# Phase 1 to phase 2 handover: PE runs ahead of the barrier, the gate row moves earlier, and set-up memsets and a store change engines

A Trainium2 kernel in raw Bass, reviewed for correctness before it was run.

## The reference

~~~python
import math
import jax, jax.numpy as jnp
from jax import lax
import numpy as np
D_MODEL = 1024
BATCH = 1
SEQ = 1024
DEPTH = 1
CHUNK = 64
EPS = 1e-6
SB_HEADS = 8
SB_HEAD_DIM = 64
SB_WIDTH = SB_HEADS * SB_HEAD_DIM
SB_BLOCK = 128
DN_HEADS = 4
DN_HEAD_DIM = 128
DN_WIDTH = DN_HEADS * DN_HEAD_DIM
CONV_WIDTH = 4
DN_CHUNK = CHUNK
ADA_SCALE = 0.3
IN_SIZES = [SB_WIDTH] * 4 + [DN_WIDTH] * 4 + [DN_HEADS] * 2 + [D_MODEL] * 2
IN_COLS = sum(IN_SIZES)
IN_SPLITS = [int(s) for s in np.cumsum(IN_SIZES)[:-1]]
kernel_name = "hybrid_stickbreak_gated_deltanet_block"
def rms_norm(x, g):
    xf = x.astype(jnp.float32)
    y = xf * lax.rsqrt(jnp.mean(xf * xf, axis=-1, keepdims=True) + EPS)
    return (y * g.astype(jnp.float32)).astype(x.dtype)
def l2_norm(x):
    xf = x.astype(jnp.float32)
    return xf * lax.rsqrt(jnp.sum(xf * xf, axis=-1, keepdims=True) + EPS)
def to_heads(t, n, d):
    b, s, _ = t.shape
    return t.reshape(b, s, n, d).transpose(0, 2, 1, 3)
def from_heads(t):
    b, h, s, d = t.shape
    return t.transpose(0, 2, 1, 3).reshape(b, s, h * d)
def stick_breaking_attention(q, k, v):
    S = q.shape[2]
    scale = 1.0 / math.sqrt(SB_HEAD_DIM)
    outs = []
    for start in range(0, S, SB_BLOCK):
        end = start + SB_BLOCK
        qb = q[:, :, start:end].astype(jnp.float32)
        kb = k[:, :, :end].astype(jnp.float32)
        vb = v[:, :, :end].astype(jnp.float32)
        z = jnp.einsum('bhqd,bhkd->bhqk', qb, kb) * scale
        q_pos = start + jnp.arange(SB_BLOCK)
        k_pos = jnp.arange(end)
        valid = k_pos[None, :] < q_pos[:, None]
        log_keep = jnp.where(valid, jax.nn.log_sigmoid(-z), 0.0)
        later = lax.cumsum(log_keep, axis=3, reverse=True) - log_keep
        w = jnp.where(valid, jnp.exp(jax.nn.log_sigmoid(z) + later), 0.0)
        outs.append(jnp.einsum('bhqk,bhkd->bhqd', w, vb))
    return jnp.concatenate(outs, axis=2).astype(v.dtype)
def causal_short_conv(x, w):
    K, C = w.shape
    out = lax.conv_general_dilated(x, w[:, None, :], window_strides=(1,), padding=[(K - 1, 0)],
                                   dimension_numbers=('NWC', 'WIO', 'NWC'), feature_group_count=C)
    return jax.nn.silu(out)
def gated_delta_rule(q, k, v, beta, g):
    B, H, S, Dk = q.shape
    Dv = v.shape[-1]
    C = DN_CHUNK
    N = S // C
    f32 = jnp.float32
    q = q.astype(f32) * (Dk ** -0.5)
    k, v, beta, g = k.astype(f32), v.astype(f32), beta.astype(f32), g.astype(f32)
    q, k, v = (t.reshape(B, H, N, C, t.shape[-1]) for t in (q, k, v))
    beta = beta.reshape(B, H, N, C)
    g = jnp.cumsum(g.reshape(B, H, N, C), axis=-1)
    tril = jnp.tril(jnp.ones((C, C), dtype=bool))
    strict = jnp.tril(jnp.ones((C, C), dtype=bool), -1)
    decay = jnp.exp(jnp.where(tril, g[..., :, None] - g[..., None, :], -jnp.inf))
    k_beta = k * beta[..., None]
    v_beta = v * beta[..., None]
    m = jnp.where(strict, jnp.einsum('bhnid,bhnjd->bhnij', k_beta, k) * decay, 0.0)
    u = lax.linalg.triangular_solve(m, v_beta, left_side=True, lower=True, unit_diagonal=True)
    w = lax.linalg.triangular_solve(m, k_beta * jnp.exp(g)[..., None], left_side=True,
                                    lower=True, unit_diagonal=True)
    intra = jnp.where(tril, jnp.einsum('bhnid,bhnjd->bhnij', q, k) * decay, 0.0)
    xs = tuple(jnp.moveaxis(t, 2, 0) for t in (q, k, u, w, g, intra))
    def step(state, inp):
        qc, kc, uc, wc, gc, ac = inp
        v_new = uc - jnp.einsum('bhcd,bhde->bhce', wc, state)
        o = (jnp.einsum('bhcd,bhde->bhce', qc * jnp.exp(gc)[..., None], state)
             + jnp.einsum('bhij,bhje->bhie', ac, v_new))
        g_last = gc[..., -1]
        state = (state * jnp.exp(g_last)[..., None, None]
                 + jnp.einsum('bhcd,bhce->bhde', kc * jnp.exp(g_last[..., None] - gc)[..., None], v_new))
        return state, o
    _, o = lax.scan(step, jnp.zeros((B, H, Dk, Dv), f32), xs)
    return jnp.moveaxis(o, 0, 2).reshape(B, H, S, Dv)
def hybrid_layer(x, c, ada_w, ada_b, norm_g, w_in, sb_q_g, sb_k_g, conv_w, dn_a_log,
                 dn_dt_bias, dn_norm_g, w_branch_sb, w_branch_dn, w_out):
    B, S, _ = x.shape
    mod = jax.nn.silu(c) @ ada_w + ada_b
    shift, scale, gate = jnp.split(mod, 3, axis=-1)
    h = rms_norm(x, norm_g) * (1.0 + scale[:, None]) + shift[:, None]
    p = h @ w_in
    (sb_q, sb_k, sb_v, sb_z, dn_q, dn_k, dn_v, dn_z, dn_b, dn_a,
     merge_sb, merge_dn) = jnp.split(p, IN_SPLITS, axis=-1)
    qa = rms_norm(to_heads(sb_q, SB_HEADS, SB_HEAD_DIM), sb_q_g)
    ka = rms_norm(to_heads(sb_k, SB_HEADS, SB_HEAD_DIM), sb_k_g)
    va = to_heads(sb_v, SB_HEADS, SB_HEAD_DIM)
    o_sb = from_heads(stick_breaking_attention(qa, ka, va)) * jax.nn.silu(sb_z)
    qkv = causal_short_conv(jnp.concatenate([dn_q, dn_k, dn_v], axis=-1), conv_w)
    qb, kb, vb = jnp.split(qkv, 3, axis=-1)
    qb = l2_norm(to_heads(qb, DN_HEADS, DN_HEAD_DIM))
    kb = l2_norm(to_heads(kb, DN_HEADS, DN_HEAD_DIM))
    vb = to_heads(vb, DN_HEADS, DN_HEAD_DIM)
    beta = jax.nn.sigmoid(dn_b.astype(jnp.float32)).transpose(0, 2, 1)
    log_decay = (-jnp.exp(dn_a_log.astype(jnp.float32))
                 * jax.nn.softplus(dn_a.astype(jnp.float32) + dn_dt_bias.astype(jnp.float32)))
    log_decay = log_decay.transpose(0, 2, 1)
    o_dn = gated_delta_rule(qb, kb, vb, beta, log_decay)
    o_dn = o_dn.transpose(0, 2, 1, 3)
    z_dn = dn_z.reshape(B, S, DN_HEADS, DN_HEAD_DIM).astype(jnp.float32)
    o_dn = (rms_norm(o_dn, dn_norm_g) * jax.nn.silu(z_dn)).reshape(B, S, DN_WIDTH).astype(x.dtype)
    y = (jax.nn.sigmoid(merge_sb) * (o_sb @ w_branch_sb)
         + jax.nn.sigmoid(merge_dn) * (o_dn @ w_branch_dn))
    out = y @ w_out
    return x + gate[:, None] * out
def setup_inputs(seed: int = 0) -> dict:
    key = jax.random.key(seed)
    ks = jax.random.split(key, 16)
    f32 = jnp.float32
    D = D_MODEL
    nrm = lambda k, shape, s: jax.random.normal(k, shape, f32) * s
    dt = jnp.exp(jax.random.uniform(ks[10], (DEPTH, DN_HEADS), f32, math.log(1e-3), math.log(1e-1)))
    return {
        "x": nrm(ks[0], (BATCH, SEQ, D), 1.0),
        "c": nrm(ks[1], (BATCH, D), 1.0),
        "ada_w": nrm(ks[2], (DEPTH, D, 3 * D), ADA_SCALE * D ** -0.5),
        "ada_b": nrm(ks[3], (DEPTH, 3 * D), 0.02),
        "norm_g": 1.0 + nrm(ks[4], (DEPTH, D), 0.02),
        "w_in": nrm(ks[5], (DEPTH, D, IN_COLS), D ** -0.5),
        "sb_q_g": 1.0 + nrm(ks[6], (DEPTH, SB_HEAD_DIM), 0.02),
        "sb_k_g": 1.0 + nrm(ks[7], (DEPTH, SB_HEAD_DIM), 0.02),
        "conv_w": nrm(ks[8], (DEPTH, CONV_WIDTH, 3 * DN_WIDTH), CONV_WIDTH ** -0.5),
        "dn_a_log": jnp.log(jax.random.uniform(ks[9], (DEPTH, DN_HEADS), f32, 1.0, 16.0)),
        "dn_dt_bias": dt + jnp.log(-jnp.expm1(-dt)),
        "dn_norm_g": 1.0 + nrm(ks[11], (DEPTH, DN_HEAD_DIM), 0.02),
        "w_branch_sb": nrm(ks[12], (DEPTH, SB_WIDTH, D), SB_WIDTH ** -0.5),
        "w_branch_dn": nrm(ks[13], (DEPTH, DN_WIDTH, D), DN_WIDTH ** -0.5),
        "w_out": nrm(ks[14], (DEPTH, D, D), D ** -0.5),
    }
def reference(x, c, ada_w, ada_b, norm_g, w_in, sb_q_g, sb_k_g, conv_w, dn_a_log,
              dn_dt_bias, dn_norm_g, w_branch_sb, w_branch_dn, w_out):
    for l in range(DEPTH):
        x = hybrid_layer(x, c, ada_w[l], ada_b[l], norm_g[l], w_in[l], sb_q_g[l], sb_k_g[l],
                         conv_w[l], dn_a_log[l], dn_dt_bias[l], dn_norm_g[l],
                         w_branch_sb[l], w_branch_dn[l], w_out[l])
    return x
_drawn_inputs = setup_inputs
def setup_inputs(seed=0):
    import zlib
    import numpy as np
    out = dict(_drawn_inputs(seed))
    spreads = {}
    factors = {'ada_b': 6.337,
     'norm_g': 8.0,
     'sb_q_g': 8.0,
     'sb_k_g': 8.0,
     'dn_a_log': 6.049,
     'dn_dt_bias': 2.745,
     'dn_norm_g': 8.0}
    for name, (base, spread) in spreads.items():
        noise = np.random.default_rng([zlib.crc32(name.encode()), seed]).standard_normal(out[name].shape)
        drawn = base * np.exp(spread * noise) if base else spread * noise
        out[name] = __import__('jax').numpy.asarray(drawn.astype(out[name].dtype))
    for name, factor in factors.items():
        out[name] = (out[name] * factor).astype(out[name].dtype)
    return out
~~~

## The kernel before

This version passed the check below.

Parts that the change does not touch are left out, as marked.

~~~python
from contextlib import ExitStack
import numpy as np
import concourse.bass as bass
from concourse import mybir
F32 = mybir.dt.float32
F32R = mybir.dt.float32r
ALU = mybir.AluOpType
ACT = mybir.ActivationFunctionType
X = mybir.AxisListType.X
P = 128
EPS = 1e-6
MASKED = -(2.0 ** 100)
EXP_MAX = 40.0
KB = 1024
def constants():
    a = np.arange(P)
    row, col = a[:, None], a[None, :]
    blocks = [
        row == col,
        np.ones((P, P)),
        row >= col,
        row < col,
# ... lines 23 to 28 left out
def hybrid_block(nc, x, c, ada_w, ada_b, norm_g, w_in, sb_q_g, sb_k_g, conv_w, dn_a_log, dn_dt_bias,
                 dn_norm_g, w_branch_sb, w_branch_dn, w_out, const, out, upto=99):
    _, S, D = x.shape
    ST, KT = S // P, D // P
    SBW, DNW = w_branch_sb.shape[1], w_branch_dn.shape[1]
    HD = sb_q_g.shape[1]
    SBH = SBW // HD
    DND = dn_norm_g.shape[1]
    DNH = DNW // DND
    TAPS = conv_w.shape[1]
    assert (S, D, HD, DND, TAPS) == (1024, 1024, 64, 128, 4) and SBW == DNW == 512
    PAIRS = SBH // 2
    CT = 3 * DNW // P
    ZT = SBW // P
    COL_SBZ = 3 * SBW
    COL_DN = 4 * SBW
    COL_DNZ = COL_DN + 3 * DNW
    COL_BA = COL_DNZ + DNW
    COL_MSB = COL_BA + 2 * DNH
    COL_MDN = COL_MSB + D
    ctx = ExitStack()
    with ctx:
        base = (nc.sbuf_base + 31) // 32 * 32
        size = (nc.sbuf_usable_end - base) // 32 * 32
        ctx.enter_context(nc.sbuf_tensor("arena", [P, size // 4], F32))
# ... lines 54 to 61 left out
        def sem(name):
            return ctx.enter_context(nc.semaphore(name))
        psum = ctx.enter_context(nc.psum_tensor("psum", [P, 8, 512], F32))
# ... lines 65 to 75 left out
        V_C, V_NG, V_AB, V_CW, V_DG = 0, KT, 2 * KT, 5 * KT, 5 * KT + TAPS * CT
# ... lines 77 to 82 left out
        REND = size
        WB = 2 * DNH
# ... lines 85 to 123 left out
        NC, NW = 4, 6
# ... lines 125 to 138 left out
        NB = ST * DNH
        zst = high("zst", [P, 2, 512])
        inv = low("inv", [P, NB, P])
        AT = low("AT", [P, ST] + W4[1:])
# ... lines 143 to 184 left out
        o_dram = nc.dram_tensor("o_scratch", (ZT, P, S), F32, kind="Internal").ap()
        v_dram = nc.dram_tensor("v_scratch", (1 + S, SBW), F32, kind="Internal").ap()
        m_dram = nc.dram_tensor("m_scratch", (P, NB, P), F32, kind="Internal").ap()
        i_dram = nc.dram_tensor("i_scratch", (2, P, 32, 32), F32, kind="Internal").ap()
        z_dram = nc.dram_tensor("z_scratch", (2 * ZT + 2 * KT, P, S), F32, kind="Internal").ap()
        phase_end = sem("phase_end")
        act_chain, dve_chain = sem("act_chain"), sem("dve_chain")
        chained = {}
        def link(eng, chain, ins):
            chained[chain.name] = chained.get(chain.name, 0) + 1
            ins.then_inc(chain, 1)
            eng.wait_ge(chain, chained[chain.name])
        def end_phase(eng, n):
            eng.drain().then_inc(phase_end, 1)
            eng.wait_ge(phase_end, 5 * n)
        def newton(dve, total, scale, eps, y, tmp, outp, factor=1.0):
            a, b = tmp
# ... lines 202 to 206 left out
        def three(out_, lh, ll, rh, rl, first, last):
            nc.tensor.matmul(out_, lh, rh, start=first, stop=False)
            nc.tensor.matmul(out_, lh, rl, start=False, stop=False)
            return nc.tensor.matmul(out_, ll, rh, start=False, stop=last)
        def cast(ap):
            return ap.bitcast(F32)
        par_in = sem("par_in")
        const_in = sem("const_in")
        x_in = [sem(f"x_in{i}") for i in range(ST // 2)]
        ada_in = [sem(f"ada_in{i}") for i in range(3)]
        par_t, par_ok = sem("par_t"), sem("par_ok")
        ec_ok = sem("ec_ok")
        y_ok, xn_ok, xt_mm = (sem(n) for n in ("y_ok", "xn_ok", "xt_mm"))
        mod_part, mod_mm, mod_ok, hf_ok = (sem(n) for n in ("mod_part", "mod_mm", "mod_ok", "hf_ok"))
        hlo_ok = sem("hlo_ok")
        w1_in = [sem(f"w1_in{i}") for i in range(2)]
        w1_hi, w1_lo, r_mm, r_ok = (sem(n) for n in ("w1_hi", "w1_lo", "r_mm", "r_ok"))
        par1_in = sem("par1_in")
        adag_in = [sem(f"adag_in{i}") for i in range(2)]
        gate_part, gacc_ok, gate_mm = sem("gate_part"), sem("gacc_ok"), sem("gate_mm")
        ss1_ok, y1_ok = sem("ss1_ok"), sem("y1_ok")
        const_v = const.rearrange("p (n q) -> p n q", q=P)
        w_v = w_in[0].rearrange("(t p) n -> p t n", p=P)
        ada_v = ada_w[0].rearrange("(t p) n -> p t n", p=P)
        x_v = x[0].rearrange("(t p) d -> p t d", p=P)
        out_v = out[0].rearrange("(t p) d -> p t d", p=P)
        NCH = 3 * SBW // 256
        FIRST = ST - 1
        def ada_of(kt):
            return ada[:, (kt + 1) % 3]
        def have_ada(eng, kt):
            eng.wait_ge(ada_in[kt % 3], 32 * (kt // 3 + 1))
        def sp_0(sp):
            def load_x(i):
                sp.dma_start(xrow[:, 2 * i:2 * i + 2, :], x_v[:, 2 * i:2 * i + 2, :]).then_inc(x_in[i], 16)
            load_x(0)
            sp.dma_start(ident[:], const_v[:, 0]).then_inc(const_in, 16)
            sp.dma_start(ones[:], const_v[:, 1]).then_inc(const_in, 16)
            for row0, n, src in (
                (V_C, KT, c[0].rearrange("(t p) -> t p", p=P)),
# ... lines 247 to 313 left out
        def act_0(act):
# ... lines 315 to 329 left out
            def keep_turned(half, kt):
                act.wait_ge(xt_mm, KT * half + kt + 1)
                nc.scalar.copy(hturn[:, kt, 512 * half:512 * half + 512], turned(half, kt)).then_inc(xt_ok, 1)
            def high_w():
                act.wait_ge(w1_in[0], 32)
                nc.scalar.copy(w1hi[:, :, 0:KT // 2, 0:256], w1raw[:, :, 0:KT // 2, 0:256]).then_inc(w1_hi, 1)
            def modulate(kt):
                act.wait_ge(mod_mm, kt + 1)
# ... lines 338 to 370 left out
        def dve_0(dve):
# ... lines 372 to 379 left out
            def low_h(kt):
                dve.wait_ge(hf_ok, kt + 1)
                nc.vector.tensor_tensor(hlo[:, kt], hst[:, kt % 2], cast(hhi[:, kt]), ALU.subtract).then_inc(hlo_ok, 1)
            def low_w(half):
                dve.wait_ge(w1_hi, half + 1)
# ... lines 385 to 420 left out
        def low_of(ch):
            return w1lo2[:] if ch == 2 else w1lo[:, ch % 2 if ch < 2 else (ch + 1) % 2 if ch < NCH - 1 else 0]
        def slot_free(eng, ch):
            if ch == 2:
                eng.wait_ge(hlo_ok, KT)
            else:
                eng.wait_ge(r_mm, ST if ch < NCH - 1 else 3 * ST)
        def high_1(dve, ch):
            dve.wait_ge(w1_in[ch % 2], 32 + 16 * (ch // 2 + (ch == NCH - 1)))
            slot_free(dve, ch)
            n = width_1(ch)
# ... lines 432 to 438 left out
        def low_2(dve):
            dve.wait_ge(w1_hi, 3)
            nc.vector.tensor_tensor(w1lo2[:], w1raw[:, 0, :, 0:256], cast(w1hi2[:]), ALU.subtract).then_inc(w1_lo, 1)
        def pool_0(pool):
            pass
        GG = D // P
        no_value = adab[32:33, 0:SBW]
        vd_out = sem("a_vd_out")
        def sp_1(sp):
            sp.dma_start(gain[:, 0], sb_q_g.to_broadcast([P, HD])).then_inc(par1_in, 16)
            sp.dma_start(gain[:, 1], sb_k_g.to_broadcast([P, HD])).then_inc(par1_in, 16)
            sp.dma_start(alog[:], dn_a_log.to_broadcast([P, DNH])).then_inc(par1_in, 16)
            sp.dma_start(dtb[:], dn_dt_bias.to_broadcast([P, DNH])).then_inc(par1_in, 16)
            for g in range(GG):
                if g == 0:
                    sp.wait_ge(sqx_ok, ST)
                if g >= 2:
                    sp.wait_ge(gate_part, g - 1)
                sp.dma_start(adag[:, g % 2], ada_v[:, :, 2 * D + P * g:2 * D + P * g + P]).then_inc(adag_in[g % 2], 16)
                if g in (3, 7):
                    load_w1(sp, 4 + g // 7)
            sp.wait_ge(par1_in, 64)
            sp.dma_start(adab[0:1, :], ada_b[:, 2 * D:3 * D]).then_inc(par1_in, 16)
            sp.wait_ge(w1_lo, NCH)
            sp.dma_start(v_dram[0:1], no_value).then_inc(vd_out, 16)
            sp.wait_ge(r_mm, (NCH - 2) * ST)
            load_w3(sp, 0)
        def first_chunks(pe):
# ... lines 467 to 477 left out
                pe.wait_ge(hlo_ok, kt + 1)
                for i in range(FIRST):
                    st = (i + 2) % FIRST
                    if kt == 0:
                        pe.wait_ge(xt_ok, min(KT + 2 + i, 2 * KT))
                    t = tile(st, kt)
                    if kt == KT - 1:
                        t.then_inc(r_mm, 1)
            pe.wait_ge(mod_ok, KT)
            for kt in range(KT):
                t = tile(FIRST, kt)
            t.then_inc(r_mm, 1)
        def pe_1(pe):
            first_chunks(pe)
            for ch in range(2, NCH):
                pe.wait_ge(w1_hi, ch + 1)
                pe.wait_ge(w1_lo, ch + 1)
                for st in range(ST):
                    n = (ch - 1) * ST + st
                    pe.wait_ge(r_ok, n - 2 if ch == 2 and st < 4 else n - 3)
                    for kt in range(KT):
                        w = [t[:, kt, 0:width_1(ch)] for t in (high_of(ch), low_of(ch))]
                        t = three(bank(n % 4)[:, 0:width_1(ch)], hhi[:, kt, P * st:P * st + P],
                                  hlo[:, kt, P * st:P * st + P], w[0], w[1], kt == 0, kt == KT - 1)
                    t.then_inc(r_mm, 1)
            pe.wait_ge(r_ok, ST)
            pe.wait_ge(gacc_ok, 1)
            pe.wait_ge(par1_in, 80)
            for half in range(2):
                nc.tensor.matmul(bank(5 + half), ones[:], gacc[:, 512 * half:512 * half + 512], start=True, stop=False)
                t = nc.tensor.matmul(bank(5 + half), ones[0:1, :], adab[0:1, 512 * half:512 * half + 512],
                                     start=False, stop=True)
            t.then_inc(gate_mm, 1)
        def act_1(act):
            for st in range(ST):
                act.wait_ge(r_mm, st + 1)
                t = (st + 2) % FIRST if st < FIRST else st
                nc.scalar.copy(rows[:, 0, t, :], bank(t)).then_inc(r_ok, 1)
            for n in range(ST, (NCH - 1) * ST):
                ch, st = n // ST + 1, n % ST
                act.wait_ge(r_mm, n + 1)
                if ch == NCH - 1:
                    nc.scalar.copy(ba[:, st, :], bank(n % 4)[:, 256:256 + WB])
                nc.scalar.copy(rows[:, ch // 2, st, 256 * (ch % 2):256 * (ch % 2) + 256],
                               bank(n % 4)[:, 0:256]).then_inc(r_ok, 1)
                if n in (2 * ST + 7, 4 * ST + 3):
                    act.wait_ge(ss1_ok, 1 if n < 4 * ST else 2)
                    link(act, act_chain, nc.scalar.activation(y1[:], ss1[:], ACT.Ln, bias=eps_ap[:, 0:1], scale=1.0 / HD))
                    nc.scalar.activation(y1[:], y1[:], ACT.Exp, scale=-0.5).then_inc(y1_ok, 1)
            act.wait_ge(gate_mm, 1)
            nc.scalar.copy(gate[:], psum[:, 5:7, :].rearrange("p a b -> p (a b)"))
        def dve_1(dve):
            def gate_sum(g):
                dve.wait_ge(adag_in[g % 2], 16 * (g // 2 + 1))
                weighted_sum(dve, gacc[:, P * g:P * g + P], adag[:, g % 2], gate_part)
            def squares(part):
                for st in range(ST):
                    t = nc.vector.tensor_tensor(sq1[:, st % 2], rows[:, part, st], rows[:, part, st], ALU.mult)
                    link(dve, dve_chain, t)
                    t = nc.vector.tensor_reduce(ss1[:, SBH * st:SBH * (st + 1)],
                                                sq1[:, st % 2].rearrange("p (h d) -> p h d", d=HD), X, ALU.add)
                t.then_inc(ss1_ok, 1)
            def normalize(part):
                dve.wait_ge(y1_ok, part + 1)
                link(dve, dve_chain, newton(dve, ss1[:], 1.0 / HD, EPS, y1[:], (nt1[:, 0], nt1[:, 1]),
                                            rstd1[:].rearrange("p s h -> p (s h)")))
                for st in range(ST):
                    v = rows[:, part, st].rearrange("p (h d) -> p h d", d=HD)
                    t = nc.vector.tensor_tensor(v, v, rstd1[:, st, :, None].to_broadcast([P, SBH, HD]), ALU.mult)
                    if part:
                        link(dve, dve_chain, t)
                        nc.vector.tensor_tensor(v, v, gain[:, 2, None, :].to_broadcast([P, SBH, HD]), ALU.mult)
            high_1(dve, 2)
            low_2(dve)
            high_1(dve, 3)
            dve.wait_ge(par1_in, 64)
            nc.vector.scalar_tensor_tensor(out=gain[:, 2], in0=gain[:, 0], scalar=float(HD) ** -0.5, in1=gain[:, 1],
                                           op0=ALU.mult, op1=ALU.mult)
            for g in range(GG // 2):
                gate_sum(g)
            high_1(dve, 4)
            for g in range(GG // 2, GG):
                gate_sum(g)
            dve.drain().then_inc(gacc_ok, 1)
            dve.wait_ge(r_ok, ST)
            squares(0)
            normalize(0)
            high_1(dve, 5)
            dve.wait_ge(r_ok, 3 * ST)
            squares(1)
            normalize(1)
            dve.wait_ge(r_mm, (NCH - 2) * ST)
            split_hi(dve, 0)
        def pool_1(pool):
            for ch in range(3, NCH):
                low_1(pool, ch)
            pool.wait_ge(r_mm, (NCH - 2) * ST)
            split_lo(pool, 0)
        NF = 2 * ZT + 2 * KT
# ... lines 577 to 590 left out
        d_mm, z_mm4 = sem("d_mm"), sem("z_mm4")
        def used(eng, i):
            if T3 <= i < T4:
                eng.wait_ge(d_mm, 2 * (i - T3 + 1))
            elif i < T6:
                eng.wait_ge(z_mm4, 2 * ((i if i < T3 else i - CT) + 1))
            else:
                eng.wait_ge(br_mm, 2 * (i - T6) + 2)
        def weights(i):
            return tuple(w3x) if i == 1 else (w3hi[:, i % 2], w3lo[:, i % 2])
# ... lines 601 to 610 left out
        def split_lo(pool, i):
# ... lines 612 to 614 left out
            hi, lo = weights(i)
            nc.gpsimd.tensor_tensor(lo, w3raw[:], cast(hi), ALU.subtract).then_inc(w3_lo, 1)
        def have_w3(pe, i):
            pe.wait_ge(w3_hi, i + 1)
            pe.wait_ge(w3_lo, i + 1)
        def project(out_, i, half, k0=0, k1=KT, moving=(hhi, hlo), ends=(True, True)):
            hi, lo = weights(i)
            for kt in range(k0, k1):
# ... lines 623 to 629 left out
        PRE, MID, HOP, SOLVE, BACK, LEVEL, SCAN, TAIL = 3, 6, 32, 36, 40, 12, 11, 8
        AT_MID = PRE * ST
        AT_HOP = AT_MID + MID * ST
        AT_SOLVE = AT_HOP + HOP
        AT_BACK = AT_SOLVE + SOLVE
        AT_LEVEL = AT_BACK + BACK
        AT_SCAN = AT_LEVEL + LEVEL
        AT_TAIL = AT_SCAN + SCAN * ST
        BEFORE = 16
        PIECES = 2 * KT
        NPIECES = NF * PIECES
        AFTER = (F2 * PIECES + BEFORE + AT_TAIL + TAIL) // KT
# ... lines 642 to 661 left out
        FILL_BANK = 6
# ... lines 663 to 675 left out
        def copy_fill_2(act, step):
            done = sum(k for at, k in fill_at.items() if at <= step)
            if fill_at.get(step, 0) and done % KT == 0:
                m = done // KT - 1
                act.wait_ge(z_mm4, m + 1)
                if m >= 1:
                    act.wait_ge(z_out[(m - 1) % 2], 16 * ((m + 1) // 2))
                nc.scalar.copy(zst2, bank(FILL_BANK).rearrange("p (a b) -> p a b", b=P)).then_inc(zc_ok, 1)
                store_z(act, m, zst2)
        def copy_z(act, n):
            if n % KT == KT - 1:
                act.wait_ge(z_mm4, n // KT + 1)
                if n // KT >= 2:
                    act.wait_ge(z_out[n // KT % 2], 16 * (n // KT // 2))
                nc.scalar.copy(zst[:, n // KT % 2], fill_bank(n // KT)).then_inc(zc_ok, 1)
                store_z(act, n // KT, zst[:, n // KT % 2].rearrange("p (a b) -> p a b", b=P))
            if n % PIECES == 11 and fill_tile(n) + 2 <= T6:
# ... lines 693 to 700 left out
        NST = len(steps)
        PER = 2 * ST
# ... lines 703 to 719 left out
        TURNS = ((1, 0), (1, 1), (0, 1), (0, 0))
# ... lines 721 to 723 left out
        (c2_in, c2_ok, v_in, e_in, dv_ok, ve_mm, ve_ok, z_mm, keep_ok, scan_ok, q_mm, fh_ok, fl_ok, dup_ok, t_mm, w_ok,
         v_mm, o_ok) = (sem("a_" + n) for n in (
             "c2_in", "c2_ok", "v_in", "e_in", "dv_ok", "ve_mm", "ve_ok", "z_mm", "keep_ok", "scan_ok", "q_mm", "fh_ok",
             "fl_ok", "dup_ok", "t_mm", "w_ok", "v_mm", "o_ok"))
        o_out = [sem(f"a_o_out{i}") for i in range(2)]
        def z_cols(n):
            return psum[:, 2 * (n % 2):2 * (n % 2) + 2, :].rearrange("p a b -> p (a b)")[:, 0:keys(n)]
        def turn_bank(u):
            return bank((4, 5, 0, 7)[u] if u < 4 else 1 + 2 * (u % 2))
        def t_cols(n, a):
            return bank(4 + tile_of[n, a] % 2)[:, 0:min(512, keys(n) - 512 * a)]
        def o_bank(m):
            return bank(7)
        def half_of(u):
            part, half = TURNS[u % 4]
            return u // 4 % 2, part, slice(512 * half, 512 * half + 512)
        def sp_2(sp):
            sp.dma_start(v_dram[1:1 + S].rearrange("(t p) n -> p t n", p=P), rows[:, 2]).then_inc(vd_out, 16)
            sp.dma_start(floor[:, S - P:S], const_v[:, 6]).then_inc(c2_in, 16)
            def second_half(u):
                pp, _, cols = half_of(u)
                sp.wait_ge(fh_ok, u + 1)
                sp.dma_start(cast(qk[HD:P, pp, 1, :, cols]), cast(qk[0:HD, pp, 1, :, cols])).then_inc(dup_ok, 16)
            for u in range(2):
                second_half(u)
            sp.wait_ge(vd_out, 32)
            sp.dma_start(vE[:], v_dram[1:1 + S].rearrange("(t p) n -> t p n", p=P)[:, P - 1]).then_inc(e_in, 16)
            sp.dma_start(vsh[:], v_dram[0:S].rearrange("(t p) n -> p t n", p=P)).then_inc(v_in, 16)
            load_w3(sp, 1)
            for n in range(NST + 5):
                if n == 2 * PER:
                    load_w3(sp, 2)
                u = turn_at(n)
                if u is not None and u % 4 < 2:
                    second_half(u)
                m = (n - 5) // 2
                if n >= 5 and n % 2:
                    pair, qb, _ = steps[2 * m]
                    sp.wait_ge(o_ok, m + 1)
                    sp.dma_start(o_dram[pair, :, P * qb:P * qb + P], ost[:, m % 2]).then_inc(o_out[m % 2], 16)
            for b in range(2):
                sp.wait_ge(o_out[b], 16 * NST // 4)
                sp.wait_ge(z_out[b], 16 * F2)
        def pe_2(pe):
            def turn(u):
                part, half = TURNS[u % 4]
                if u >= 4:
                    pe.wait_ge(fl_ok, u - 1)
                for j in range(4):
                    f = nc.tensor.transpose(turn_bank(u)[:, P * j:P * j + P],
                                            rows[:, part, 4 * half + j, P * (u // 4):P * (u // 4) + P], ident[:, :])
                f.then_inc(q_mm, 1)
            def scores(n):
                pair, qb, head = steps[n]
                if n % PER == 0:
                    pe.wait_ge(fl_ok, 4 * pair + 3)
                    pe.wait_ge(dup_ok, 32 * (pair + 1))
                if n % PER == 1:
                    pe.wait_ge(fl_ok, 4 * pair + 4)
                if n >= 2:
                    pe.wait_ge(keep_ok, n - 1)
                q, k_hi, k_lo = (qk[:, pair % 2, i, head] for i in range(3))
                for c0 in range(0, keys(n), 512):
                    c1 = min(c0 + 512, keys(n))
                    z = bank(2 * (n % 2) + c0 // 512)
                    nc.tensor.matmul(z[:, 0:c1 - c0], q[:, P * qb:P * qb + P], k_hi[:, c0:c1], start=True,
                                     stop=False, skip_group_check=True)
                    m = nc.tensor.matmul(z[:, 0:c1 - c0], q[:, P * qb:P * qb + P], k_lo[:, c0:c1], start=False,
                                         stop=True, skip_group_check=True)
                m.then_inc(z_mm, 1)
            def flips(n):
# ... lines 795 to 803 left out
            def values(m, a):
# ... lines 805 to 807 left out
                    pe.wait_ge(dv_ok, pair + 1)
                    pe.wait_ge(ve_ok, 1)
                    if m >= 1:
                        pe.wait_ge(o_ok, m)
                for kb_ in range(4 * a, min(4 * a + 4, qb + 1)):
                    for head in range(2):
                        h0 = HD * head
                        v = nc.tensor.matmul(o_bank(m)[h0:h0 + HD, 0:P],
                                             rows[:, 2, kb_, P * pair + h0:P * pair + h0 + HD],
                                             wT_slots[tile_of[2 * m + head, a] % NW][:, kb_ - 4 * a],
                                             start=kb_ == 0, stop=kb_ == qb, skip_group_check=True)
                v.then_inc(v_mm, 1)
            for u in range(4):
                turn(u)
            fill_2(pe, -1)
            pe.wait_ge(c2_ok, 2)
            scores(0)
            scores(1)
            pe.wait_ge(e_in, 16)
            for pair in range(PAIRS):
                t = nc.tensor.transpose(bank(7)[:, ST * pair:ST * pair + ST], vE[:, P * pair:P * pair + P], ident[0:ST, 0:ST])
            t.then_inc(ve_mm, 1)
            for n in range(NST + 5):
                if n + 2 < NST:
                    scores(n + 2)
                fill_2(pe, n)
                if turn_at(n) is not None:
                    turn(turn_at(n))
                if 1 <= n <= NST:
                    flips(n - 1)
                m, a = (n - 3) // 2, (n - 3) % 2
                if n >= 3 and (m, a) in part_of:
                    values(m, a)
        def act_2(act):
            act.preload_act_table_set("sigmoid_and_others")
            def high(u):
                pp, part, cols = half_of(u)
                act.wait_ge(q_mm, u + 1)
                if u == 4:
                    act.wait_ge(dv_ok, PAIRS)
                for head in range(2):
                    t = nc.scalar.copy(qk[0:HD, pp, part, head, cols], turn_bank(u)[HD * head:HD * head + HD])
                t.then_inc(fh_ok, 1)
            def keep(n):
                act.wait_ge(z_mm, n + 1)
                if n >= NC:
                    act.wait_ge(t_mm, first_tile[n - NC + 1])
                nc.scalar.activation(stick[:, n % NC, 0:keys(n)], z_cols(n), ACT.Sigmoid, scale=-1.0).then_inc(keep_ok, 1)
            def copy_w(n, a):
# ... lines 857 to 860 left out
                w = min(512, keys(n) - 512 * a)
                nc.scalar.copy(wT_slots[t % NW][:, 0:w // P], t_cols(n, a).rearrange("p (a b) -> p a b", b=P)).then_inc(w_ok, 1)
            def copy_out(m):
                pair, qb, _ = steps[2 * m]
# ... lines 865 to 889 left out
        def dve_2(dve):
            def low(u):
                pp, part, cols = half_of(u)
                dve.wait_ge(fh_ok, u + 1)
                for head in range(2):
                    out_ = qk[0:HD, pp, 2, head, cols] if part else qk[HD:P, pp, 0, head, cols]
                    t = nc.vector.tensor_tensor(out_, turn_bank(u)[HD * head:HD * head + HD],
                                                cast(qk[0:HD, pp, part, head, cols]), ALU.subtract)
                t.then_inc(fl_ok, 1)
            def scan(n):
                dve.wait_ge(keep_ok, n + 1)
                p_ = stick[:, n % NC, 0:keys(n)][:, ::-1]
                nc.vector.tensor_tensor_scan(p_, p_, floor[:, S - keys(n):S][:, ::-1], 1.0, ALU.mult,
                                             ALU.max).then_inc(scan_ok, 1)
            nc.vector.memset(cast(qk[HD:P, 0, 2]), 0.0)
            nc.vector.memset(floor[:, 0:S - P], 0.0).then_inc(c2_ok, 1)
            for u in range(4):
                low(u)
            dve.wait_ge(c2_in, 16)
            dve.wait_ge(c2_ok, 2)
            scan(0)
            dve.wait_ge(ve_mm, 1)
            nc.vector.tensor_copy(vTe[:].rearrange("p a b -> p (a b)"), bank(7)[:, 0:PAIRS * ST]).then_inc(ve_ok, 1)
            for n in range(1, NST + 1):
                if n < NST:
                    scan(n)
                if turn_at(n - 1) is not None:
                    low(turn_at(n - 1))
                if n in (13, 3 * PER):
                    split_hi(dve, 1 if n == 13 else 2)
        def pool_2(pool):
            nc.gpsimd.memset(cast(qk[HD:P, 1, 2]), 0.0).then_inc(c2_ok, 1)
            pool.wait_ge(v_in, 16)
            pool.wait_ge(c2_ok, 2)
            for pair in range(PAIRS):
                v = rows[:, 2, :, P * pair:P * pair + P]
                nc.gpsimd.tensor_tensor(v, vsh[:, :, P * pair:P * pair + P], v, ALU.subtract).then_inc(dv_ok, 1)
            pool.wait_ge(q_mm, 8)
            split_lo(pool, 1)
            split_lo(pool, 2)
        names = ("tr sq y n uld vt va D dec G AT mout bin sub iout vin T32 c32 Y32 v32 X64 x64 T64 c64 Y64 v64 ktr kc KS R "
                 "QS qe Y xs xr SU S AV o so oy on OT aOT pre const bias cum e4 state")
        g = {n: sem("g_" + n) for n in names.split()}
        (pad_ok, tap_ok, cv_ok) = (sem("d_" + n) for n in ("pad_ok", "tap_ok", "cv_ok"))
        pre_a, pre_b = sem("pre_a"), sem("pre_b")
        def decays_exp(act):
# ... lines 936 to 940 left out
        def decays_in(dve):
# ... lines 942 to 945 left out
            ch(nc.vector.tensor_tensor(t1, a_in, dtb[:, None, :].to_broadcast([P, ST, DNH]), ALU.add))
            nc.vector.tensor_scalar(ldec[:], t1, EXP_MAX, None, ALU.min).then_inc(pre_a, 1)
            dve.wait_ge(pre_b, 1)
            ch(nc.vector.tensor_tensor(t1, t1, ldec[:], ALU.max))
            ch(nc.vector.tensor_scalar(t0, t0, 1.0, None, ALU.add))
            ch(nc.vector.reciprocal(beta[:], t0))
            ch(nc.vector.scalar_tensor_tensor(out=ldec[:], in0=t1, scalar=-1.0,
                                              in1=expa[:, None, :].to_broadcast([P, ST, DNH]), op0=ALU.mult,
                                              op1=ALU.mult))
            dve.drain().then_inc(g["pre"], 1)
        def pe_3(pe):
            for i in range(CT):
# ... lines 958 to 985 left out
        def dve_3(dve):
# ... lines 987 to 989 left out
            for i in range(CT):
# ... lines 991 to 998 left out
                tap = [paramT[:, V_CW + CT * k + i:V_CW + CT * k + i + 1] for k in range(TAPS)]
                nc.vector.tensor_scalar(acc, xpad[:, i % 2, 0:S], tap[0], None, ALU.mult).then_inc(tap_ok, 1)
                for k in range(1, TAPS):
                    dve.wait_ge(tap_ok, 1 + TAPS * i + k)
                    nc.vector.scalar_tensor_tensor(out=acc, in0=xpad[:, i % 2, k:k + S], scalar=tap[k], in1=acc,
                                                   op0=ALU.mult, op1=ALU.add).then_inc(tap_ok, 1)
        def pool_3(pool):
            for i in range(1, CT + 1):
# ... lines 1007 to 1053 left out
        def pe_4(pe):
# ... lines 1055 to 1073 left out
            def decays(r):
# ... lines 1075 to 1080 left out
                nc.tensor.matmul(bank(5), c4raw[:, 2], flat(uld[:, r % 2]), start=False, stop=True,
                                 skip_group_check=True).then_inc(g["D"], 1)
            def products(r):
                if r >= 2:
# ... lines 1085 to 1232 left out
            for r in range(ST):
                turn_output(r)
            pe.drain().then_inc(phase_end, 1)
            for n in range(KT * AFTER, NPIECES):
                z_piece(pe, n)
        def act_4(act):
# ... lines 1239 to 1263 left out
            def copy_turn_64(e):
                act.wait_ge(g["X64"], e + 1)
                if e >= 1:
                    act.wait_ge(g["T64"], e)
                nc.scalar.copy(X64[:].rearrange("p n i -> p (n i)"), bank(4)[0:64]).then_inc(g["x64"], 1)
            def copy_below_64(e):
                act.wait_ge(g["T64"], e + 1)
                if e >= 1:
                    act.wait_ge(g["Y64"], e)
                nc.scalar.copy(T64[64:P].rearrange("p n i -> p (n i)"), bank(5)[64:P]).then_inc(g["c64"], 1)
            def copy_keys(r):
                act.wait_ge(g["ktr"], r + 1)
                if r >= 2:
                    act.wait_ge(g["SU"], r - 1)
                nc.scalar.copy(flat(kr[:, r % 2]), bank(5)).then_inc(g["kc"], 1)
            def scaled_queries(r):
                act.wait_ge(g["QS"], r + 1)
# ... lines 1281 to 1298 left out
            def copy_out_t(r):
                act.wait_ge(g["OT"], r + 1)
                nc.scalar.copy(dnT[:, 0:DNH, P * r:P * r + P], by_head(bank(r % 2))).then_inc(g["aOT"], 1)
            act.preload_act_table_set("natural_log_exp_and_others")
            z(-BEFORE, 0)
# ... lines 1304 to 1341 left out
            for r in range(ST):
                copy_out_t(r)
            act.drain().then_inc(phase_end, 1)
        def dve_4(dve):
            ch = lambda ins: link(dve, dve_chain, ins)
# ... lines 1347 to 1473 left out
            z(AT_TAIL, AT_TAIL + TAIL)
            dve.drain().then_inc(phase_end, 1)
        def pool_4(pool):
            def z(a, b):
                for n in range(a, b):
                    next_lo(pool, F2 * PIECES + BEFORE + n)
            def log_decays(r):
                if r >= 2:
                    pool.wait_ge(g["D"], r - 1)
                nc.gpsimd.tensor_tensor(uld[:, r % 2], every(c4raw[:, 1]), along(ldec[:, r]), ALU.mult).then_inc(g["uld"], 1)
            z(-BEFORE, 0)
            pool.wait_ge(g["pre"], 1)
# ... lines 1486 to 1494 left out
            z(AT_HOP, AT_TAIL + TAIL)
            pool.drain().then_inc(phase_end, 1)
        z_in = [sem(f"z_in{i}") for i in range(ZT)]
        zs_silu, g_ok, ohi_ok, olo_ok = (sem("gz_" + n) for n in ("silu", "g_ok", "ohi", "olo"))
# ... lines 1499 to 1521 left out
        def act_5(act):
# ... lines 1523 to 1525 left out
            def high_part(i):
                act.wait_ge(g_ok, i + 1)
                nc.scalar.copy(ohi[:, i, :], zraw[:, i, :]).then_inc(ohi_ok, 1)
            def gate_act(i):
                silu_z(i)
# ... lines 1531 to 1534 left out
        def dve_5(dve):
# ... lines 1536 to 1543 left out
            def low_part(i):
                dve.wait_ge(ohi_ok, i + 1)
                nc.vector.tensor_tensor(olo[:, i, :], zraw[:, i, :], cast(ohi[:, i, :]), ALU.subtract).then_inc(olo_ok, 1)
            def gate_dve(i):
                gated(i)
# ... lines 1549 to 1558 left out
        X_ROWS = 16
# ... lines 1560 to 1612 left out
        def pool_6(pool):
            def low(n):
                pool.wait_ge(y_hi, n + 1)
                nc.gpsimd.tensor_tensor(hlo[:, n // 2, rows_of(n % 2)], sg[:, n // 2 % 2, 0, rows_of(n % 2)],
                                        cast(hhi[:, n // 2, rows_of(n % 2)]), ALU.subtract).then_inc(y_lo, 1)
            for n in range(2 * KT):
                i, half = n // 2, n % 2
# ... lines 1620 to 1622 left out
                a, b = (sg[:, i % 2, branch, rows_of(half)] for branch in range(2))
                nc.gpsimd.tensor_tensor(a, a, b, ALU.add).then_inc(yt_ok, 1)
                if n >= 1:
                    low(n - 1)
            low(2 * KT - 1)
        def split_w7(dve, n):
# ... lines 1629 to 1632 left out
            dve.wait_ge(w7_hi, n + 1)
            nc.vector.tensor_tensor(w7lo[half][:, kts], raw, cast(w7hi[half][:, kts]), ALU.subtract).then_inc(w7_lo, 1)
        def sp_7(sp):
            sp.wait_ge(br_mm, 2 * KT)
# ... lines 1637 to 1666 left out
        def dve_7(dve):
            for n in range(2 * ST):
# ... lines 1669 to 1677 left out
                dve.wait_ge(t_ok, n + 1)
                nc.vector.tensor_tensor(res[:, n % 4], res[:, n % 4], xres[:, n % 4], ALU.add).then_inc(res_ok, 1)
        block = ctx.enter_context(nc.Block())
        @block.sync
# ... lines 1682 to 1685 left out
            sp_2(sp)
            end_phase(sp, 2)
            sp.dma_start(c4raw[:], const_v[:, 5:8]).then_inc(g["const"], 16)
            for i in range(1, CT + 1):
                load_w3(sp, T3 + i)
            end_phase(sp, 3)
            sp_4(sp)
            sp_6(sp)
            sp_7(sp)
        def run(eng, *phases):
            for n, phase in enumerate(phases):
                phase(eng)
                if n in (1, 2) or n == 3 and eng is not nc.tensor:
                    end_phase(eng, n)
                elif n == 3:
                    eng.drain().then_inc(phase_end, 1)
        @block.tensor
        def _(pe):
            run(pe, pe_0, pe_1, pe_2, pe_3, pe_4, pe_6, pe_7)
        @block.scalar
        def _(act):
            run(act, act_0, act_1, act_2, act_3, act_4, act_5, act_6)
        @block.vector
        def _(dve):
            run(dve, dve_0, dve_1, dve_2, dve_3, dve_4, dve_5, dve_6, dve_7)
        @block.gpsimd
        def _(pool):
            run(pool, pool_0, pool_1, pool_2, pool_3, pool_4, pool_5, pool_6)
INPUTS = ["x", "c", "ada_w", "ada_b", "norm_g", "w_in", "sb_q_g", "sb_k_g", "conv_w", "dn_a_log", "dn_dt_bias",
          "dn_norm_g", "w_branch_sb", "w_branch_dn", "w_out"]
def kernel(**inputs):
# ... lines 1717 to 1721 left out
    args = [nc.dram_tensor(n, a.shape, mybir.dt.from_np(a.dtype), kind="ExternalInput").ap()
            for n, a in arrays.items()]
    out = nc.dram_tensor("out", inputs["x"].shape, F32, kind="ExternalOutput").ap()
# ... lines 1725 to 1727 left out
~~~

## The change

The change lets the tensor engine start the attention phase without waiting for the other four engines at the phase-1 barrier; it only signals its own completion. The query and key transposes and the first filler projection then overlap the tail of phase 1, ordered by `n1_ok` and `r_ok`. To free PSUM banks 5 and 6 in time, the gate row is computed and copied before the last projection chunk, with its bias folded into `gacc` on the vector engine. Start-up work in phase 2 is shortened by moving memsets to gpsimd, the value store to the scalar queue, and the sigmoid table load into phase 1.

~~~diff
--- before.py
+++ after.py
@@ -223,9 +223,9 @@
         w1_hi, w1_lo, r_mm, r_ok = (sem(n) for n in ("w1_hi", "w1_lo", "r_mm", "r_ok"))
         par1_in = sem("par1_in")
         adag_in = [sem(f"adag_in{i}") for i in range(2)]
         gate_part, gacc_ok, gate_mm = sem("gate_part"), sem("gacc_ok"), sem("gate_mm")
-        ss1_ok, y1_ok = sem("ss1_ok"), sem("y1_ok")
+        ss1_ok, y1_ok, n1_ok = sem("ss1_ok"), sem("y1_ok"), sem("n1_ok")
         const_v = const.rearrange("p (n q) -> p n q", q=P)
         w_v = w_in[0].rearrange("(t p) n -> p t n", p=P)
         ada_v = ada_w[0].rearrange("(t p) n -> p t n", p=P)
         x_v = x[0].rearrange("(t p) d -> p t d", p=P)
@@ -486,11 +486,19 @@
             pe.wait_ge(mod_ok, KT)
             for kt in range(KT):
                 t = tile(FIRST, kt)
             t.then_inc(r_mm, 1)
+        def gate_rows(pe):
+            pe.wait_ge(r_ok, ST)
+            pe.wait_ge(gacc_ok, 1)
+            for half in range(2):
+                t = nc.tensor.matmul(bank(5 + half), ones[:], gacc[:, 512 * half:512 * half + 512], start=True, stop=True)
+            t.then_inc(gate_mm, 1)
         def pe_1(pe):
             first_chunks(pe)
             for ch in range(2, NCH):
+                if ch == NCH - 1:
+                    gate_rows(pe)
                 pe.wait_ge(w1_hi, ch + 1)
                 pe.wait_ge(w1_lo, ch + 1)
                 for st in range(ST):
                     n = (ch - 1) * ST + st
@@ -499,23 +507,18 @@
                         w = [t[:, kt, 0:width_1(ch)] for t in (high_of(ch), low_of(ch))]
                         t = three(bank(n % 4)[:, 0:width_1(ch)], hhi[:, kt, P * st:P * st + P],
                                   hlo[:, kt, P * st:P * st + P], w[0], w[1], kt == 0, kt == KT - 1)
                     t.then_inc(r_mm, 1)
-            pe.wait_ge(r_ok, ST)
-            pe.wait_ge(gacc_ok, 1)
-            pe.wait_ge(par1_in, 80)
-            for half in range(2):
-                nc.tensor.matmul(bank(5 + half), ones[:], gacc[:, 512 * half:512 * half + 512], start=True, stop=False)
-                t = nc.tensor.matmul(bank(5 + half), ones[0:1, :], adab[0:1, 512 * half:512 * half + 512],
-                                     start=False, stop=True)
-            t.then_inc(gate_mm, 1)
         def act_1(act):
             for st in range(ST):
                 act.wait_ge(r_mm, st + 1)
                 t = (st + 2) % FIRST if st < FIRST else st
                 nc.scalar.copy(rows[:, 0, t, :], bank(t)).then_inc(r_ok, 1)
             for n in range(ST, (NCH - 1) * ST):
                 ch, st = n // ST + 1, n % ST
+                if ch == NCH - 1 and st == 0:
+                    act.wait_ge(gate_mm, 1)
+                    nc.scalar.copy(gate[:], psum[:, 5:7, :].rearrange("p a b -> p (a b)"))
                 act.wait_ge(r_mm, n + 1)
                 if ch == NCH - 1:
                     nc.scalar.copy(ba[:, st, :], bank(n % 4)[:, 256:256 + WB])
                 nc.scalar.copy(rows[:, ch // 2, st, 256 * (ch % 2):256 * (ch % 2) + 256],
@@ -523,10 +526,10 @@
                 if n in (2 * ST + 7, 4 * ST + 3):
                     act.wait_ge(ss1_ok, 1 if n < 4 * ST else 2)
                     link(act, act_chain, nc.scalar.activation(y1[:], ss1[:], ACT.Ln, bias=eps_ap[:, 0:1], scale=1.0 / HD))
                     nc.scalar.activation(y1[:], y1[:], ACT.Exp, scale=-0.5).then_inc(y1_ok, 1)
-            act.wait_ge(gate_mm, 1)
-            nc.scalar.copy(gate[:], psum[:, 5:7, :].rearrange("p a b -> p (a b)"))
+                    if n >= 4 * ST:
+                        act.preload_act_table_set("sigmoid_and_others")
         def dve_1(dve):
             def gate_sum(g):
                 dve.wait_ge(adag_in[g % 2], 16 * (g // 2 + 1))
                 weighted_sum(dve, gacc[:, P * g:P * g + P], adag[:, g % 2], gate_part)
@@ -545,9 +548,11 @@
                     v = rows[:, part, st].rearrange("p (h d) -> p h d", d=HD)
                     t = nc.vector.tensor_tensor(v, v, rstd1[:, st, :, None].to_broadcast([P, SBH, HD]), ALU.mult)
                     if part:
                         link(dve, dve_chain, t)
-                        nc.vector.tensor_tensor(v, v, gain[:, 2, None, :].to_broadcast([P, SBH, HD]), ALU.mult)
+                        t = nc.vector.tensor_tensor(v, v, gain[:, 2, None, :].to_broadcast([P, SBH, HD]), ALU.mult)
+                if part:
+                    t.then_inc(n1_ok, 1)
             high_1(dve, 2)
             low_2(dve)
             high_1(dve, 3)
             dve.wait_ge(par1_in, 64)
@@ -557,9 +562,11 @@
                 gate_sum(g)
             high_1(dve, 4)
             for g in range(GG // 2, GG):
                 gate_sum(g)
-            dve.drain().then_inc(gacc_ok, 1)
+            dve.wait_ge(par1_in, 80)
+            dve.wait_ge(gate_part, GG)
+            nc.vector.tensor_tensor(gacc[0:1, :], gacc[0:1, :], adab[0:1, :], ALU.add).then_inc(gacc_ok, 1)
             dve.wait_ge(r_ok, ST)
             squares(0)
             normalize(0)
             high_1(dve, 5)
@@ -737,9 +744,8 @@
         def half_of(u):
             part, half = TURNS[u % 4]
             return u // 4 % 2, part, slice(512 * half, 512 * half + 512)
         def sp_2(sp):
-            sp.dma_start(v_dram[1:1 + S].rearrange("(t p) n -> p t n", p=P), rows[:, 2]).then_inc(vd_out, 16)
             sp.dma_start(floor[:, S - P:S], const_v[:, 6]).then_inc(c2_in, 16)
             def second_half(u):
                 pp, _, cols = half_of(u)
                 sp.wait_ge(fh_ok, u + 1)
@@ -768,14 +774,18 @@
             def turn(u):
                 part, half = TURNS[u % 4]
                 if u >= 4:
                     pe.wait_ge(fl_ok, u - 1)
+                elif u == 2:
+                    pe.wait_ge(r_ok, (NCH - 1) * ST)
                 for j in range(4):
                     f = nc.tensor.transpose(turn_bank(u)[:, P * j:P * j + P],
                                             rows[:, part, 4 * half + j, P * (u // 4):P * (u // 4) + P], ident[:, :])
                 f.then_inc(q_mm, 1)
             def scores(n):
                 pair, qb, head = steps[n]
+                if n == PER:
+                    pe.wait_ge(c2_ok, 3)
                 if n % PER == 0:
                     pe.wait_ge(fl_ok, 4 * pair + 3)
                     pe.wait_ge(dup_ok, 32 * (pair + 1))
                 if n % PER == 1:
@@ -816,12 +826,14 @@
                                              rows[:, 2, kb_, P * pair + h0:P * pair + h0 + HD],
                                              wT_slots[tile_of[2 * m + head, a] % NW][:, kb_ - 4 * a],
                                              start=kb_ == 0, stop=kb_ == qb, skip_group_check=True)
                 v.then_inc(v_mm, 1)
+            pe.wait_ge(n1_ok, 1)
+            pe.wait_ge(r_ok, (NCH - 2) * ST + 1)
             for u in range(4):
                 turn(u)
             fill_2(pe, -1)
-            pe.wait_ge(c2_ok, 2)
+            pe.wait_ge(c2_ok, 1)
             scores(0)
             scores(1)
             pe.wait_ge(e_in, 16)
             for pair in range(PAIRS):
@@ -838,9 +850,9 @@
                 m, a = (n - 3) // 2, (n - 3) % 2
                 if n >= 3 and (m, a) in part_of:
                     values(m, a)
         def act_2(act):
-            act.preload_act_table_set("sigmoid_and_others")
+            act.dma_start(v_dram[1:1 + S].rearrange("(t p) n -> p t n", p=P), rows[:, 2]).then_inc(vd_out, 16)
             def high(u):
                 pp, part, cols = half_of(u)
                 act.wait_ge(q_mm, u + 1)
                 if u == 4:
@@ -900,10 +912,8 @@
                 dve.wait_ge(keep_ok, n + 1)
                 p_ = stick[:, n % NC, 0:keys(n)][:, ::-1]
                 nc.vector.tensor_tensor_scan(p_, p_, floor[:, S - keys(n):S][:, ::-1], 1.0, ALU.mult,
                                              ALU.max).then_inc(scan_ok, 1)
-            nc.vector.memset(cast(qk[HD:P, 0, 2]), 0.0)
-            nc.vector.memset(floor[:, 0:S - P], 0.0).then_inc(c2_ok, 1)
             for u in range(4):
                 low(u)
             dve.wait_ge(c2_in, 16)
             dve.wait_ge(c2_ok, 2)
@@ -917,11 +927,12 @@
                     low(turn_at(n - 1))
                 if n in (13, 3 * PER):
                     split_hi(dve, 1 if n == 13 else 2)
         def pool_2(pool):
+            nc.gpsimd.memset(cast(qk[HD:P, 0, 2]), 0.0).then_inc(c2_ok, 1)
+            nc.gpsimd.memset(floor[:, 0:S - P], 0.0).then_inc(c2_ok, 1)
             nc.gpsimd.memset(cast(qk[HD:P, 1, 2]), 0.0).then_inc(c2_ok, 1)
             pool.wait_ge(v_in, 16)
-            pool.wait_ge(c2_ok, 2)
             for pair in range(PAIRS):
                 v = rows[:, 2, :, P * pair:P * pair + P]
                 nc.gpsimd.tensor_tensor(v, vsh[:, :, P * pair:P * pair + P], v, ALU.subtract).then_inc(dv_ok, 1)
             pool.wait_ge(q_mm, 8)
@@ -1694,11 +1705,11 @@
             sp_7(sp)
         def run(eng, *phases):
             for n, phase in enumerate(phases):
                 phase(eng)
-                if n in (1, 2) or n == 3 and eng is not nc.tensor:
+                if n == 2 or n in (1, 3) and eng is not nc.tensor:
                     end_phase(eng, n)
-                elif n == 3:
+                elif n in (1, 3):
                     eng.drain().then_inc(phase_end, 1)
         @block.tensor
         def _(pe):
             run(pe, pe_0, pe_1, pe_2, pe_3, pe_4, pe_6, pe_7)
~~~

## The check

The check is the build for the chip, then a run in the instruction-level simulator with its race detector on. The run must end, and the outputs must be finite and agree with the reference within bounds. The ways it can end:

A. it passes
B. a data race: two accesses to the same memory (SBUF, PSUM or DRAM) that nothing orders, a PSUM bank conflict among them
C. a semaphore race: a wait that different increments can meet, or an increment or clear that is not ordered with a wait and can change what the wait sees
D. deadlock or hang: instructions wait on each other for ever, whether the build finds the cycle, the simulator stops, or the run times out
E. NaN or inf turns up in an output or on the way
F. wrong values: finite, but they differ from the reference by more than the check allows
G. a read of memory that was never written or still holds another tile's data, or an access out of bounds
H. the build refuses the kernel: no space, an operand or instruction that the hardware rules do not allow, or a check of the builder such as low-precision accumulation
I. the chip stops the program with an error

## The review, before the run

Constants: ST = 8 and NCH = 6. `r_ok` ends at 40 and `r_mm` at 40. The first 8 counts cover chunks 0 and 1; chunks 2 to 5 are n = 8..39.

**PSUM after the barrier is dropped for PE.** The turns write banks 4, 5, 0 and 7.
- Banks 4 and 7 were last used by the first chunks, whose copies are the first 8 counts of `r_ok`.
- Bank 5 is read by the gate copy. That copy precedes the n = 32 copy on the in-order scalar engine, and the n = 32 copy is count 33. `pe.wait_ge(r_ok, (NCH - 2) * ST + 1)` is 33, so turn(1) and the filler in bank 6 follow it. The existing `ba` copy already relies on a later `r_ok` in the same way.
- Bank 0 is last used at n = 36. Turn 2 waits for `(NCH - 1) * ST` = 40, which also frees banks 1 to 3 for `scores(0)` and `scores(1)`.
- `gate_rows` writes banks 5 and 6 after `r_ok` >= 8, while chunks 2 to 5 use only banks 0 to 3.

**rows.** Turns read parts 0 and 1 in normalized form. `n1_ok` sits on the last multiply of `normalize(1)`, after `normalize(0)` on the same engine. `ss1_ok` already relies on the last instruction covering earlier ones.

**Gate sum.** `weighted_sum` is not shown, but `sp.wait_ge(gate_part, g - 1)` before reuse of `adag` fits only one increment per call, at its end. `dve.wait_ge(gate_part, GG)` therefore covers all 8 slices. `par1_in` 80 needs the fifth DMA, which is issued only after 64. Adding `adab` to row 0 alone and summing with `ones` adds the bias once, as the old K = 1 matmul did. Both inputs start at partition 0.

**Deadlock.**
- The vector engine now waits for `adab` before `squares(0)`. SP issues that load after `load_w1(sp, 5)`. The raw slot for chunk 5 should need only the chunk 3 splits, and `high_1(dve, 3)` precedes the gate sums.
- `gate_rows` waits on `gacc_ok`, which precedes `high_1(dve, 5)`. Chunk 5 needs that split anyway.
- The scalar engine waits on `gate_mm` only at n = 32, after everything PE needs for chunk 4.
- PE's early waits (`n1_ok`, `r_ok` 40, the first w3 split) are all met in phase 1, and its `phase_end` signal is sent before them.

**phase_end.** PE still adds one per phase. Its second increment follows `fl_ok`, `keep_ok`, `dv_ok` and `e_in`. Each comes from an engine past its wait for 5, so it cannot satisfy a phase-1 wait early. The drain still precedes the first increment, so PE's phase-1 reads are finished before others reuse SBUF.

**c2_ok.** All three increments now come from gpsimd in program order: `qk[HD:P, 0, 2]`, `floor`, `qk[HD:P, 1, 2]`. PE waits 1 before `scores(0)`, DVE waits 2 before `scan(0)`, and PE waits 3 at n == PER = 16, where pair 1 starts. The dropped gpsimd wait guarded no operand of the subtraction; `v_in` covers `vsh`.

**v_dram.** The store moves to the scalar queue after that engine's barrier, so `rows[:, 2]` is complete. `vd_out` totals 32 from two DMAs. SP waits for all 32 before loading `vE` and `vsh`, and gpsimd overwrites `rows[:, 2]` only after `v_in`.

**Table load.** It follows the second Exp, at n = 35. Only copies remain in phase 1, and the Trainium skill (ScalarE: Activation LUTs) lists copy among the cheap functions present in every set.

**Remaining doubt.** The place that deserves the least trust is the earlier write of `gate`. It used to follow every chunk 5 matmul and now no wait holds it behind them, so an SBUF overlap with chunk 5's weight slots would race. The layout lines are not shown, but `gate` must live to the end of the kernel and is unlikely to share those slots. The other unseen point is that `fill_2(pe, -1)` must call `have_w3` for tile 0 now that no barrier stands behind it; the helper exists for that purpose.

A 0.80, B 0.09, C 0.02, D 0.03, E 0.01, F 0.02, G 0.01, H 0.02, I 0.00

Forecast: A

## The result

The version failed with a data race.

~~~text
RaceCondition: Serialization hazard (Pool instruction with Q7 core 0 writing SBUF partitions 64-79 then Pool instruction with Q7 core 4 writing SBUF partitions 64-79): the earlier instruction is Pool instruction #10 and engine Pool is only synchronized with Pool instructions through #9 when the current instruction issues; two Q7 cores both reading, or both writing, the same 16 SBUF partitions at the same time can corrupt data and hang the Pool engine (seen on trn2 hardware). Make the Pool engine wait for the earlier instruction's completion before it issues the current one.
Earlier instruction:
I-9486 :  PL Memset wait:S[phase_end]>=5 out=[dt.float32@qk_90_set+790528:[[12288, 64], [1, 2048]]] mode=Const constant=0  update:S[a_c2_ok]++1
Current instruction:
I-9487 :  PL Memset out=[dt.float32@floor_100_set:[[1024, 128], [1, 896]]] mode=Const constant=0  update:S[a_c2_ok]++1
~~~

## The repair

A later version passed the same check. Against the failing version:

~~~diff
--- before.py
+++ after.py
@@ -923,21 +923,24 @@
             for n in range(1, NST + 1):
                 if n < NST:
                     scan(n)
                 if turn_at(n - 1) is not None:
                     low(turn_at(n - 1))
                 if n in (13, 3 * PER):
                     split_hi(dve, 1 if n == 13 else 2)
         def pool_2(pool):
             nc.gpsimd.memset(cast(qk[HD:P, 0, 2]), 0.0).then_inc(c2_ok, 1)
+            pool.wait_ge(c2_ok, 1)
             nc.gpsimd.memset(floor[:, 0:S - P], 0.0).then_inc(c2_ok, 1)
+            pool.wait_ge(c2_ok, 2)
             nc.gpsimd.memset(cast(qk[HD:P, 1, 2]), 0.0).then_inc(c2_ok, 1)
             pool.wait_ge(v_in, 16)
+            pool.wait_ge(c2_ok, 3)
             for pair in range(PAIRS):
                 v = rows[:, 2, :, P * pair:P * pair + P]
                 nc.gpsimd.tensor_tensor(v, vsh[:, :, P * pair:P * pair + P], v, ALU.subtract).then_inc(dv_ok, 1)
             pool.wait_ge(q_mm, 8)
             split_lo(pool, 1)
             split_lo(pool, 2)
         names = ("tr sq y n uld vt va D dec G AT mout bin sub iout vin T32 c32 Y32 v32 X64 x64 T64 c64 Y64 v64 ktr kc KS R "
                  "QS qe Y xs xr SU S AV o so oy on OT aOT pre const bias cum e4 state")
         g = {n: sem("g_" + n) for n in names.split()}
~~~

## Why

**The lines.** In `pool_2` the failing version issues three gpsimd memsets with no wait between them: `cast(qk[HD:P, 0, 2])`, `floor[:, 0:S - P]`, `cast(qk[HD:P, 1, 2])`. The version before had only the last of these on gpsimd. The other two ran on the vector engine in `dve_2`.

**How the message comes about.** The two printed instructions are the first two memsets.
- The earlier has `out=[dt.float32@qk_90_set+790528:[[12288, 64], [1, 2048]]]`. 790528 = 64 · 12288 + 4096, so it starts at partition 64 and covers 64 partitions. That is `HD:P` with `HD` = 64. The 4096 is two blocks of 2 · 1024 elements, which is index 2 of pair 0.
- The current one has `[[1024, 128], [1, 896]]`: all 128 partitions and S − P = 896 columns of `floor`.

The message puts Q7 core 0 on partitions 64-79 for the first and core 4 on the same partitions for the second. The checker therefore assigns cores by position within the instruction. The first 16 partitions of a memset that starts at 64 go to core 0. In a memset that starts at 0, partitions 64-79 are the fifth group and go to core 4.

The Trainium skill (GPSIMD Engine Reference) says a core begins the next Pool instruction as soon as its own share of the current one is done. Core 4 need not wait for core 0, so both may write those 16 partitions at once. The barrier does not help: `wait:S[phase_end]>=5` stands in front of the first memset, and the Pool engine is synchronized only through #9 while that memset is #10. The rule as printed is about the same 16 partitions, not the same bytes. `qk` and `floor` need not overlap for it to fire.

**The repair.**
- `pool.wait_ge(c2_ok, 1)` removes the reported pair. `c2_ok` reaches 1 only when the first memset completes, so core 4 cannot start on `floor` earlier.
- `pool.wait_ge(c2_ok, 2)` separates `floor` from the third memset, which starts at partition 64 again: core 4, then core 0, on partitions 64-79.
- `pool.wait_ge(c2_ok, 3)` separates the third memset from the first `nc.gpsimd.tensor_tensor` on `rows[:, 2, ...]`, which covers all partitions. `v_in` counts only the `vsh` load and does not show that the memset has ended.

The third wait restores what the change deleted. Before it, `c2_ok` had two increments in all, one from the vector engine's `floor` memset and one from the gpsimd memset. `pool.wait_ge(c2_ok, 2)` therefore held the subtraction until the gpsimd memset was done.

These waits cure the fault: each is on a real completion, which is what the message asks for. They cannot deadlock, since each waits on increments from gpsimd instructions issued before it. PE's waits for 1 and 3 and the vector engine's wait for 2 are unchanged.

**What has nothing to do with it.** The dropped PE barrier, `n1_ok`, the early gate row, the value store on the scalar queue and the table load all stay in the version that passed.

**Not settled.** The run stopped at the first pair. That the second and third pairs would also be refused follows from the same arithmetic, but is not run with only the first wait added.

## On a chip

Yes, it could do harm: the tool message says that two Q7 cores writing the same 16 partitions at once can corrupt data and hang the Pool engine, and that this was seen on trn2 hardware. The Trainium skill (GPSIMD Engine Reference) supports the overlap, since consecutive Pool instructions do not hold the cores to each other. No chip run of this kernel is shown.

## The review in hindsight

The review reached the right lines and passed them. It wrote "All three increments now come from gpsimd in program order" and counted `c2_ok` only for PE and the vector engine. It took issue order on gpsimd as enough among the memsets themselves.

It then wrote "The dropped gpsimd wait guarded no operand of the subtraction; `v_in` covers `vsh`." That judges a wait by operands alone. In the version before, `c2_ok` had exactly two increments, one of them from gpsimd itself, so the wait for 2 also held gpsimd until its own memset ended.

The code showed the warning signs: `qk[HD:P, ...]` starts at partition 64, `floor[:, ...]` and `rows[:, 2, ...]` start at 0, and no gpsimd wait stood between the memsets. The rule that consecutive Pool instructions are no barrier between Q7 cores was a reason to look here. That cores are assigned by position within an instruction, and that the rule extends to writes of different bytes in the same partitions, comes from the tool message. The doubts that the review named, the `gate` buffer and `fill_2(pe, -1)`, concern code that the passing version leaves unchanged.

## What to carry to other kernels

When work moves to gpsimd, list its consecutive instructions with their start partitions and treat the eight Q7 cores as separate workers. If two of them, adjacent or not, have operands that are both read, or both written, start at different partitions and share a group of 16, put a wait on the first one's completion, or an explicit drain, before the second, even where their bytes do not overlap. Before deleting a wait, count which increments it needs: one that an engine makes for its own earlier instruction may be the only thing ordering that engine with itself.
